# A change to a kernel

A Trainium2 kernel in Tile for eight cores. Each change is traced through the code before it is run; then its result is given, and at the end why.

## The reference

~~~python
import math
import jax, jax.numpy as jnp
from jax import lax
import numpy as np
D_MODEL = 1024
BATCH = 1
SEQ = 2048
DEPTH = 1
CHUNK = 64
Q_BLOCK = 128
HEAD_DIM = 64
D_MIX = D_MODEL
A_HEADS = 8
A_WIDTH = A_HEADS * HEAD_DIM
A_KV_DIM = HEAD_DIM
IDX_HEADS = 4
IDX_DIM = 64
TOPK_MAX = 256
B_HEADS = 8
B_KV_HEADS = 2
B_GROUP = B_HEADS // B_KV_HEADS
B_WIDTH = B_HEADS * HEAD_DIM
WINDOW = 128
WIN_CHUNKS = WINDOW // CHUNK
N_ALIBI = A_HEADS + B_HEADS
ALPHA = (2 * DEPTH) ** 0.25
BETA = (8 * DEPTH) ** -0.25
LN_EPS = 1e-5
SPLITS = (A_WIDTH, A_KV_DIM, A_KV_DIM, A_WIDTH, IDX_HEADS * IDX_DIM, IDX_DIM, IDX_HEADS,
          B_WIDTH, B_KV_HEADS * HEAD_DIM, B_KV_HEADS * HEAD_DIM, B_WIDTH)
IN_COLS = sum(SPLITS)
V_SLICES = (2, 9)
kernel_name = "hybrid_dsa_swa_sink_deepnorm"
def alibi_slopes(n):
    return np.array([2.0 ** (-8.0 * (i + 1) / n) for i in range(n)], dtype=np.float32)
def layer_norm(x, g, b):
    xf = x.astype(jnp.float32)
    mu = jnp.mean(xf, axis=-1, keepdims=True)
    var = jnp.mean(jnp.square(xf - mu), axis=-1, keepdims=True)
    y = (xf - mu) * lax.rsqrt(var + LN_EPS)
    return (y * g.astype(jnp.float32) + b.astype(jnp.float32)).astype(x.dtype)
def sparse_indexed_attention(qa, ka, va, qi, ki, wi, slopes):
    bn, L, _ = qa.shape
    k_top = min(TOPK_MAX, L // 4)
    n_blk = L // Q_BLOCK
    q_b = qa.reshape(bn, n_blk, Q_BLOCK, A_HEADS, HEAD_DIM).transpose(1, 0, 2, 3, 4)
    qi_b = qi.reshape(bn, n_blk, Q_BLOCK, IDX_HEADS, IDX_DIM).transpose(1, 0, 2, 3, 4)
    w_b = wi.reshape(bn, n_blk, Q_BLOCK, IDX_HEADS).transpose(1, 0, 2, 3)
    key_chunk = jnp.arange(L) // CHUNK
    idx_scale = IDX_HEADS ** -0.5 * IDX_DIM ** -0.5
    attn_scale = HEAD_DIM ** -0.5
    slopes = jnp.asarray(slopes)
    def one_block(args):
        blk, q_blk, qi_blk, w_blk = args
        t = blk * Q_BLOCK + jnp.arange(Q_BLOCK)
        t_chunk = t // CHUNK
        dots = jnp.einsum('bqhd,bsd->bqhs', qi_blk, ki).astype(jnp.float32)
        score = jnp.einsum('bqh,bqhs->bqs', w_blk.astype(jnp.float32) * idx_scale,
                           jax.nn.relu(dots))
        visible = key_chunk[None, :] <= t_chunk[:, None]
        score = jnp.where(visible[None], score, -jnp.inf)
        _, idx = lax.top_k(score, k_top)
        k_sel = jax.vmap(lambda kk, ii: kk[ii])(ka, idx)
        v_sel = jax.vmap(lambda vv, ii: vv[ii])(va, idx)
        logits = jnp.einsum('bqhd,bqkd->bqhk', q_blk, k_sel).astype(jnp.float32) * attn_scale
        dist = jnp.abs(t[None, :, None] - idx).astype(jnp.float32)
        logits = logits - slopes[None, None, :, None] * dist[:, :, None, :]
        valid = (idx // CHUNK) <= t_chunk[None, :, None]
        logits = jnp.where(valid[:, :, None, :], logits, -jnp.inf)
        p = jax.nn.softmax(logits, axis=-1).astype(v_sel.dtype)
        return jnp.einsum('bqhk,bqkd->bqhd', p, v_sel)
    out = lax.map(one_block, (jnp.arange(n_blk), q_b, qi_b, w_b))
    return out.transpose(1, 0, 2, 3, 4).reshape(bn, L, A_WIDTH)
def sink_window_attention(qb, kb, vb, sinks, slopes):
    bn, L, _ = qb.shape
    nc = L // CHUNK
    q = qb.reshape(bn, nc, CHUNK, B_KV_HEADS, B_GROUP, HEAD_DIM)
    k = kb.reshape(bn, nc, CHUNK, B_KV_HEADS, HEAD_DIM)
    v = vb.reshape(bn, nc, CHUNK, B_KV_HEADS, HEAD_DIM)
    pad = ((0, 0), (WIN_CHUNKS - 1, 0), (0, 0), (0, 0), (0, 0))
    kp = jnp.pad(k, pad)
    vp = jnp.pad(v, pad)
    k_band = jnp.concatenate([kp[:, j:j + nc] for j in range(WIN_CHUNKS)], axis=2)
    v_band = jnp.concatenate([vp[:, j:j + nc] for j in range(WIN_CHUNKS)], axis=2)
    logits = jnp.einsum('bcqkgd,bcskd->bckgqs', q, k_band).astype(jnp.float32) * HEAD_DIM ** -0.5
    chunk_ids = jnp.arange(nc)[:, None]
    q_pos = chunk_ids * CHUNK + jnp.arange(CHUNK)[None, :]
    k_pos = (chunk_ids - (WIN_CHUNKS - 1)) * CHUNK + jnp.arange(WINDOW)[None, :]
    dist = jnp.abs(q_pos[:, :, None] - k_pos[:, None, :]).astype(jnp.float32)
    sl = jnp.asarray(slopes).reshape(B_KV_HEADS, B_GROUP)
    logits = logits - sl[None, None, :, :, None, None] * dist[None, :, None, None, :, :]
    valid = k_pos >= 0
    logits = jnp.where(valid[None, :, None, None, None, :], logits, -jnp.inf)
    sink = jnp.broadcast_to(sinks.astype(jnp.float32).reshape(1, 1, B_KV_HEADS, B_GROUP, 1, 1),
                            logits.shape[:-1] + (1,))
    p = jax.nn.softmax(jnp.concatenate([logits, sink], axis=-1), axis=-1)[..., :-1]
    out = jnp.einsum('bckgqs,bcskd->bcqkgd', p.astype(v_band.dtype), v_band)
    return out.reshape(bn, L, B_WIDTH)
def hybrid_mixer(x, w_in, w_out, sinks):
    proj = jnp.einsum('bld,dc->blc', x, w_in)
    offsets = [int(o) for o in np.cumsum(SPLITS)[:-1]]
    qa, ka, va, ga, qi, ki, wi, qb, kb, vb, gb = jnp.split(proj, offsets, axis=-1)
    slopes = alibi_slopes(N_ALIBI)
    ya = sparse_indexed_attention(qa, ka, va, qi, ki, wi, slopes[0::2])
    yb = sink_window_attention(qb, kb, vb, sinks, slopes[1::2])
    y = jnp.concatenate([ya * jax.nn.silu(ga), yb * jax.nn.silu(gb)], axis=-1)
    return jnp.einsum('blc,cd->bld', y, w_out)
def setup_float32(seed: int = 0) -> dict:
    key = jax.random.key(0)
    k_x, k_in, k_out, k_sink, k_g, k_b = jax.random.split(key, 6)
    x = jax.random.normal(k_x, (BATCH, SEQ, D_MODEL), jnp.float32)
    col_scale = np.concatenate([np.full((s,), BETA if i in V_SLICES else 1.0, np.float32)
                                for i, s in enumerate(SPLITS)])
    w_in = (jax.random.normal(k_in, (DEPTH, D_MODEL, IN_COLS), jnp.float32)
            * (D_MODEL ** -0.5) * jnp.asarray(col_scale))
    w_out = jax.random.normal(k_out, (DEPTH, D_MIX, D_MODEL), jnp.float32) * (D_MIX ** -0.5) * BETA
    sinks = jax.random.normal(k_sink, (DEPTH, B_HEADS), jnp.float32) * 0.5
    ln_g = 1.0 + 0.02 * jax.random.normal(k_g, (DEPTH, D_MODEL), jnp.float32)
    ln_b = 0.02 * jax.random.normal(k_b, (DEPTH, D_MODEL), jnp.float32)
    return {"x": x, "w_in": w_in, "w_out": w_out, "sinks": sinks, "ln_g": ln_g, "ln_b": ln_b}
def reference_float32(x, w_in, w_out, sinks, ln_g, ln_b):
    for layer in range(DEPTH):
        y = hybrid_mixer(x, w_in[layer], w_out[layer], sinks[layer])
        x = layer_norm(ALPHA * x + y, ln_g[layer], ln_b[layer])
    return x
_drawn_inputs = setup_float32
def setup_float32(seed=0):
    import zlib
    import numpy as np
    out = dict(_drawn_inputs(seed))
    spreads = {}
    factors = {}
    for name, (base, spread) in spreads.items():
        noise = np.random.default_rng([zlib.crc32(name.encode()), seed]).standard_normal(out[name].shape)
        drawn = base * np.exp(spread * noise) if base else spread * noise
        out[name] = __import__('jax').numpy.asarray(drawn.astype(out[name].dtype))
    for name, factor in factors.items():
        out[name] = (out[name] * factor).astype(out[name].dtype)
    return out
def setup_inputs():
    return {k: jnp.asarray(v).astype(jnp.bfloat16) for k, v in setup_float32(0).items()}
def reference(**inputs):
    out = reference_float32(**{k: v.astype(jnp.float32) for k, v in inputs.items()})
    return jax.tree.map(lambda v: v.astype(jnp.bfloat16), out)
~~~

## The kernel

This version passes the check below. Parts that the changes do not touch are left out, as marked.

~~~python
import math
from statistics import NormalDist
import numpy as np
import ml_dtypes
import concourse.bass as bass
import concourse.tile as tile
from concourse import mybir
from concourse.kernels.custom_comms.mesh import tile_mesh_einops_device
from concourse.libnrt import PhysicalAddress, get_dma_mask_from_physical
from concourse.replica_groups import logical_to_physical_core_id
BF = mybir.dt.bfloat16
F32 = mybir.dt.float32
# ... lines 13 to 34 left out
def host_consts():
    ident = np.eye(128, dtype=np.float32)
# ... lines 37 to 91 left out
    tie = np.zeros((18, 2048), np.float32)
    tie[0] = -((s + 1) // 128 * 128)
    tie[1] = -((s + 1) % 128)
    tsel = np.zeros((18, 128), np.float32)
    tsel[0:2] = EPSZ
    for c in range(16):
        tie[2 + c] = np.where(s // 64 > 16 + c, NEG, 0.0)
# ... lines 99 to 110 left out
    return dict(ident=ident.astype(bf), perm=perm.astype(bf), alq=alq.reshape(8, 8, 2048).astype(bf), alk=alk.astype(bf),
                e2=e2.reshape(8, 128, 128).astype(bf), eb=eb.reshape(8, 128, 64).astype(bf),
                vis=vis, tab=tab.reshape(128, 16), tie=tie.astype(bf), tsel=tsel.astype(bf), hide=hide.reshape(128, 512).astype(bf), sm=sm,
                tq=tq, ebl=ebl, pos=s.astype(np.float32)[None])
def kernel(tc, ins, outs):
# ... lines 116 to 122 left out
    with (
# ... lines 124 to 127 left out
        tc.psum_pool(name="psl", bufs=2) as PSL,
        tc.psum_pool(name="pso", bufs=1) as PSO,
        nc.allow_low_precision("bf16"),
    ):
        def psa():
            return PSA.tile([128, 512], F32, name="ps")
        def psl():
            return PSL.tile([128, 2, 512], F32, name="pl")
# ... lines 136 to 147 left out
        ident = P.tile([128, 128], BF, name="ident")
        perm = P.tile([128, 128], BF, name="perm")
        nc.sync.dma_start(out=ident[:], in_=C["ident"][:, :])
# ... lines 151 to 162 left out
        qa = P.tile([128, 8, 256], BF, name="qa")
        R1 = P.tile([128, 8, 2, 256], BF, name="R1")
        nc.sync.dma_start(out=R1[64:72, :, 1, :], in_=C["alk"].rearrange("a (r c) -> a r c", r=8))
        nc.sync.dma_start(out=qa[64:72, :, :], in_=C["alq"][bass.ds(pid, 1), :, :].rearrange("o a (h q) -> (o a) h q", h=8))
# ... lines 167 to 179 left out
        w_qb = loadbig(1476)
# ... lines 181 to 204 left out
        tie = P.tile([128, 2048], BF, name="tie")
        nc.vector.memset(tie[:], 0.0)
        nc.gpsimd.dma_start(out=tie[0:18, :], in_=C["tie"][:, :])
# ... lines 208 to 218 left out
        for j in range(3):
            nc.gpsimd.tensor_tensor(skn[:, 0:1], skn[:, 0:1], skn[:, j + 1:j + 2], ALU.add)
        for t in range(2):
            nc.gpsimd.tensor_scalar(Z[:, t, 4:5], skn[:, 0:1], 4.0, None, ALU.add)
# ... lines 223 to 227 left out
        def keep_warm(n, ps):
            for _ in range(n):
                nc.tensor.matmul(ps, lhsT=fuel[:, 0:128], rhs=fuel[:], start=True, stop=True)
        keep_warm(10, psa()[:])
        xkT = early[:, 2048:4096].rearrange("p (k c) -> p k c", k=8)
        xqT = P.tile([128, 8, 256], BF, name="xqT")
        def xpose(src, dst, idn):
            for t in range(2):
                pt = psbf()
                for k in range(8):
                    nc.tensor.transpose(pt[:, k, :], src[:, t, 128 * k:128 * k + 128], idn[:])
                if t == 0:
                    nc.vector.tensor_copy(dst[:, :, 0:128], pt)
                else:
                    nc.vector.tensor_copy(dst[:, 0:4, 128:256], pt[:, 0:4, :])
                    nc.scalar.copy(dst[:, 4:8, 128:256], pt[:, 4:8, :])
# ... lines 244 to 246 left out
        xpose(xk, xkT, ident)
# ... lines 248 to 255 left out
        with tc.collective(replica_groups=GROUP, shared_outs=[R1[0:64]], sems=1) as cg:
            n1 = cg.remote_dma_broadcast_einops(R1[0:64].rearrange("p r a c -> p r (a c)"), S1[:].rearrange("p a c -> p (a c)"),
                                                remote_sem=cg.sems[0], repeat="R p f -> S p R f")
# ... lines 259 to 266 left out
            for t in (1, 0):
# ... lines 268 to 272 left out
                for h in range(4):
                    eng = nc.vector if t == 1 else nc.gpsimd
                    dgi = eng.tensor_scalar(dg[:, t, h, :], ident[:], wi[:, t, h:h + 1], None, ALU.mult)
# ... lines 276 to 301 left out
        def exchange2():
            with tc.collective(replica_groups=GROUP, shared_outs=[R2[:]], sems=1) as cg:
                n2 = cg.remote_dma_broadcast_einops(R2[:], S2[:], remote_sem=cg.sems[0], repeat="R p f -> S p R f")
# ... lines 305 to 314 left out
        def score_dots(t, sc):
            R = W.tile([128, 4, 512], BF, name="R")
            first = None
            for g in range(2):
                ps2 = psl()
# ... lines 320 to 328 left out
        def score_sum(t, sc, R):
            ps = psa()
            nc.tensor.matmul(ps[:], lhsT=tsel[:], rhs=tie[:, 512 * sc:512 * sc + 512], start=True, stop=False)
# ... lines 332 to 336 left out
            else:
                nc.vector.tensor_tensor(dst.rearrange("p (c s) -> p c s", s=64), ps[:].rearrange("p (c s) -> p c s", s=64),
                                        vis[:, 8 * sc:8 * sc + 8].unsqueeze(2).broadcast_to([128, 8, 64]), ALU.add)
            if sc <= t:
                nc.vector.bn_stats(bs[:, t, sc, :], ps[:])
        def proj_qa(po):
            for m in range(4):
                projT(po[:, m // 2, 256 * (m % 2):256 * (m % 2) + 256], lambda k: w_qa[:, k, 128 * m:128 * m + 128], xqT)
        def evict_qa(po, u, v, eng):
            eng(qa[0:64, 4 * u + 2 * v:4 * u + 2 * v + 2, :], po[64 * u:64 * u + 64, v].rearrange("p (b q) -> p b q", b=2), 0.125)
# ... lines 347 to 349 left out
        def wide():
            return PSO.tile([128, 2, 512], F32, name="O")
        def proj_qb():
            po = wide()
            proj_heads(po, w_qb)
            return po
        def proj_heads(po, w):
            for m in range(4):
                projT(po[:, m // 2, 256 * (m % 2):256 * (m % 2) + 256], lambda k: w[:, k, 128 * m:128 * m + 128], xqA)
        def evict_qb(po, kv, u, eng):
            eng(qb[64 * kv:64 * kv + 64, :, kv, u::2, :].rearrange("p c m i -> p m c i"),
                po[64 * u:64 * u + 64, kv, :].rearrange("p (m c i) -> p m c i", m=2, i=8), 0.125)
        gA = P.tile([128, 2, 512], BF, name="gA")
        gB = P.tile([128, 4, 256], BF, name="gB")
        silus = []
        def proj_ga():
            po = wide()
# ... lines 367 to 371 left out
        def silu(dst, po):
            silus.append(nc.scalar.activation(dst[:].rearrange("p a b -> p (a b)"), po[:].rearrange("p a b -> p (a b)"), ACTF.Silu))
        def cs(n):
            return n
        Pb = P.tile([128, 32, 64], BF, name="Pb")
        ones = P.tile([128, 64], BF, name="ones")
        nc.gpsimd.memset(ones[:], 1.0)
        vbS = P.tile([128, 16, 128], BF, name="vbS")
        def shift_vb():
            for a in range(2):
                o = 256 + 196 * a + 65
                nc.sync.dma_start(out=vbS[64:128].rearrange("p (r a) d -> p a r d", a=2)[:, a],
                                    in_=R2[0:64, :, o:o + 128])
            nc.gpsimd.memset(vbS[0:64, 0, :], 0.0)
            nc.sync.dma_start(out=vbS[0:64].rearrange("p (r a) d -> p a r d", a=2)[:, 1],
                                in_=R2[64:128, :, 256 + 65:256 + 65 + 128])
            nc.sync.dma_start(out=vbS[0:64].rearrange("p (r a) d -> p a r d", a=2)[:, 0, 1:8],
                                in_=R2[64:128, 0:7, 452 + 65:452 + 65 + 128])
        yB = P.tile([128, 32, 4, 8], BF, name="yB")
        es = P.tile([128, 4, 8], F32, name="es")
        def window_logits(g):
            ps = psa()
            for u in range(8):
                n = 8 * g + u
                c = cs(n)
                if c == 0:
                    nc.tensor.matmul(ps[:, 64 * u:64 * u + 64], lhsT=R2[:, 0, 0:128], rhs=qb[:, n],
                                     start=True, stop=True)
                    continue
                s0 = 64 * (c - 1)
                r0, o0 = s0 // 256, s0 % 256
                if o0 + 128 <= 256:
                    nc.tensor.matmul(ps[:, 64 * u:64 * u + 64], lhsT=R2[:, r0, o0:o0 + 128], rhs=qb[:, n],
                                     start=True, stop=True)
                else:
                    nc.tensor.matmul(ps[0:64, 64 * u:64 * u + 64], lhsT=R2[:, r0, 192:256], rhs=qb[:, n],
                                     start=True, stop=True)
                    nc.tensor.matmul(ps[64:128, 64 * u:64 * u + 64], lhsT=R2[:, r0 + 1, 0:64], rhs=qb[:, n],
                                     start=True, stop=True)
            return ps
        def window_exp(g, ps):
            pe_ = W.tile([128, 8, 64], BF, name="pe_")
            nc.scalar.activation(pe_[:].rearrange("p a b -> p (a b)"), ps[:], ACTF.Exp)
            return pe_
        def window_mult(g, pe_):
            nc.vector.tensor_tensor(Pb[:, 8 * g:8 * g + 8, :], pe_[:], eb[:].unsqueeze(1).broadcast_to([128, 8, 64]),
                                    ALU.mult)
            if g == 0:
# ... lines 420 to 426 stand in the diff
        def window_first_exp(ps0):
            nc.scalar.activation(pe0[64:128, :], ps0[64:128, 0:64], ACTF.Exp)
        def window_sums(g, po, pl):
            for u in range(16):
                n = 16 * g + u
                c = cs(n)
                for kv in range(2):
                    if c % 2 == 1:
                        vv = vb_blk((c - 1) // 2, kv)
                    else:
                        vv = vbS[:, c // 2, 64 * kv:64 * kv + 64]
                    for w in range(2):
                        nc.tensor.matmul(po[64 * w:64 * w + 64, 32 * u + 16 * kv:32 * u + 16 * kv + 16], lhsT=vv,
                                         rhs=Pb[:, n, 32 * kv:32 * kv + 32].rearrange("p (m w i) -> p w m i", w=2, i=8)[:, w],
                                         start=True, stop=True, skip_group_check=True)
            for w in range(2):
                nc.tensor.matmul(pl[64 * w:64 * w + 64, :], lhsT=ones[:],
                                 rhs=Pb[:, 16 * g:16 * g + 16, :].rearrange("p n (m w i) -> p w n m i", w=2, i=8)[:, w],
                                 start=True, stop=True, skip_group_check=True)
            ls = W1.tile([128, 16, 4, 8], F32, name="ls")
            rc = W1.tile([128, 512], F32, name="rc")
            return po, pl, ls, rc
        wsum = [P.tile([128, 1], F32, name="wsum%d" % t) for t in range(2)]
        def window_ls(w, t):
            nc.vector.scalar_tensor_tensor(w[2][:].rearrange("p c j i -> p c (j i)"), w[1].rearrange("p (c s) -> p c s", c=16), 0.0,
                                           es[:].rearrange("p j i -> p (j i)").unsqueeze(1).broadcast_to([128, 16, 32]), ALU.add, ALU.add,
                                           accum_out=wsum[t][:])
            nc.gpsimd.tensor_scalar(Z[:, t, 3:4], wsum[t][:], 1e19, None, ALU.is_gt)
        def window_recip(w):
            rc = w[3]
            after_table(nc.scalar.activation(rc[:], w[2][:].rearrange("p c j i -> p (c j i)"), ACTF.Ln))
            nc.scalar.activation(rc[:], rc[:], ACTF.Exp, scale=-1.0)
        def window_out(g, w):
            tmp = W1.tile([128, 512], F32, name="tmp")
            nc.vector.scalar_tensor_tensor(tmp[:], w[0], 1.0 / ALPHA, w[3][:], ALU.mult, ALU.mult)
            nc.gpsimd.tensor_tensor(yB[:, 16 * g:16 * g + 16],
                                    tmp[:].rearrange("p (c j i) -> p c j i", j=4, i=8),
                                    gB[:, :, 128 * g:128 * g + 128].rearrange("p j (c i) -> p c j i", i=8), ALU.mult)
        PB = [P.tile([128, 7168], BF, name="early"), P.tile([128, 4096], BF, name="big0"),
              P.tile([128, 4096], BF, name="big1"), P.tile([128, 8192], BF, name="big2")]
        NQ = [[128 - 16 * max(0, b - 8 * t) for b in range(8 * t + 8)] for t in range(2)]
        off = {}
        for t in range(2):
            o = u = 0
            for b in range(8 * t + 8):
                if t == 1 and b in (0, 4, 8):
# ... lines 473 to 478 left out
        def attn_logits(t, b, masked):
            nq = NQ[t][b]
            ps2 = psl()
            for g in range(2):
                lv = ps2[:, g, 0:4 * nq].rearrange("p (h q) -> p h q", h=4)
                nc.tensor.matmul(lv, lhsT=R1[0:72, b // 2, 1, 128 * (b % 2):128 * (b % 2) + 128],
                                 rhs=qa[0:72, 4 * g:4 * g + 4, 128 * t:128 * t + nq], start=True, stop=not masked)
                if masked:
                    nc.tensor.matmul(lv, lhsT=sel[t][:, 128 * b:128 * b + 128], rhs=hide[:, :, 0:nq], start=False, stop=True)
            return ps2
        def attn_exp(t, b, ps2):
            nq = NQ[t][b]
            nc.scalar.activation(Pv(t, b).rearrange("p (g h) q -> p g (h q)", g=2), ps2[:, :, 0:4 * nq], ACTF.Exp)
            if b >= 8 * t:
                nc.gpsimd.tensor_tensor(Pv(t, b)[:, :, nq - 16:nq], Pv(t, b)[:, :, nq - 16:nq], e2[:], ALU.mult)
# ... lines 494 to 500 left out
        V = nc.vector
# ... lines 502 to 517 left out
        def count(x_):
            nc.scalar.activation(junka[:], Sc[1][:], ACTF.Sign, bias=x_[:, 0, 1:2], scale=-1.0, accum_out=cS)
            V.tensor_scalar(junkd[:], Sc[0][:], x_[:, 0, 0:1], None, ALU.is_ge, ALU.add, accum_out=cA)
        def b2(m):
            return m.unsqueeze(1).broadcast_to([128, 2, 2])
        def search_stats():
# ... lines 524 to 528 left out
            V.tensor_scalar(sg.bitcast(I32), sg.bitcast(I32), 0x1FBD1DF5, None, ALU.add)
            TT(lin, tab[:, 0:3, :], sg.unsqueeze(1).broadcast_to([128, 3, 2]), ALU.mult)
            TT(lin, lin, mv[:, :, 0].unsqueeze(1).broadcast_to([128, 3, 2]), ALU.add)
# ... lines 532 to 552 left out
        def zeros_last():
            count_act(cz[2], Sc[1][:, 1024:2048], 0, 1)
            V.tensor_scalar(junkd[:], Sc[1][:, 1024:2048], tab[:, 7, 1:2], None, ALU.is_ge, ALU.add, accum_out=cz[3])
        def zeros_early():
            for u, pt in enumerate((X[1], PZ)):
                V.scalar_tensor_tensor(pt[:, 1, 0:1], cz[4 + u], -0.5, tab[:, 6, 0:1], ALU.mult, ALU.add)
                V.scalar_tensor_tensor(pt[:, 1, 1:2], cz[u], -0.5, tab[:, 6, 1:2], ALU.mult, ALU.add)
        def search_init(lin, x0):
            V.scalar_tensor_tensor(PZ[:, 1, 1:2], cz[3], -512.0, PZ[:, 1, 1:2], ALU.add, ALU.add)
            V.scalar_tensor_tensor(X[1][:, 1, 1:2], cz[2], -0.5, X[1][:, 1, 1:2], ALU.mult, ALU.add)
# ... lines 563 to 577 left out
        def search_pass(it, bg):
            G = nc.gpsimd if it > 0 else V
            x_, xp = X[it % 2], X[(it + 1) % 2]
            f, fp = x_[:, 1, :], xp[:, 1, :]
            last = it == NP - 1
            count(x_)
            if it == 0:
                search_bracket(sst[0])
            else:
                if not last:
                    G.tensor_scalar(x75, xp[:, 0, :], CLIP, None, ALU.mult)
                    G.tensor_scalar(m2[:, 0, :], fp, 0.0, None, ALU.is_gt)
                    G.tensor_scalar(m2[:, 1, :], fp, 0.0, None, ALU.is_le)
                G.tensor_tensor(e_, fp, fp, ALU.mult)
                G.tensor_scalar(m3, e_, 16.0, None, ALU.is_le)
            if not last:
                G.tensor_tensor(t_, fp, tab[:, 4, :], ALU.subtract)
                G.tensor_tensor(w_, x_[:, 0, :], xp[:, 0, :], ALU.subtract)
                G.tensor_scalar(sg_, w_, 0.0, 2 * DELTA, ALU.is_gt, ALU.mult)
                G.tensor_tensor(kd, t_, sg_, ALU.add)
                G.tensor_scalar(x25, x_[:, 0, :], 1.0 - CLIP, None, ALU.mult)
                if it > 0:
                    V.copy_predicated(SB, m2, b2(x75))
                G.tensor_tensor(HL, SB, b2(x25), ALU.add)
            bg()
            if it > 0:
                V.copy_predicated(E, b2(m3), xp)
            def diff(t, raw, sc):
                c = slice(t, t + 1)
                if not last:
                    V.scalar_tensor_tensor(d_[t], raw, -sc, kd[:, c], ALU.mult, ALU.add)
                V.scalar_tensor_tensor(f[:, c], raw, sc, tab[:, 3, c], ALU.mult, ALU.add)
            def ratio(t):
                V.reciprocal(d_[t], d_[t])
                TT(p_[t], f[:, t:t + 1], w_[:, t:t + 1], ALU.mult)
            def step(t):
                V.scalar_tensor_tensor(p_[t], p_[t], d_[t], x_[:, 0, t:t + 1], ALU.mult, ALU.add)
            def clip(t):
                V.tensor_scalar(xp[:, 0, t:t + 1], p_[t], HL[:, 0, t:t + 1], HL[:, 1, t:t + 1], ALU.max, ALU.min)
            diff(0, cA, 1.0)
            if last:
                diff(1, cS, -0.5)
                remember(x_)
            else:
                ratio(0)
                diff(1, cS, -0.5)
                step(0)
                ratio(1)
                step(1)
# ... lines 627 to 634 stand in the diff
        c16 = P.tile([128, 16], F32, name="c16")
        def pen(h):
            sl = slice(1024 * h, 1024 * h + 1024)
            nc.scalar.activation(Wt[1][:, sl], Sc[1][:, sl], ACTF.Relu, bias=nE[:, 1:2], scale=PEN)
        jj, sb = st("jj", [2]), st("sb", [2])
        def search_check():
            nc.gpsimd.tensor_scalar(jj, E[:, 1, :], -1.0, 4.25, ALU.mult, ALU.add)
            nc.gpsimd.tensor_scalar(jj, jj, 12582912.0, -12582912.0, ALU.add, ALU.add)
            nc.gpsimd.tensor_tensor(sb, E[:, 1, :], E[:, 1, :], ALU.mult)
            nc.gpsimd.tensor_scalar(sb, sb, 16.0, None, ALU.is_gt)
            nc.gpsimd.tensor_tensor(sb, sb, tab[:, 5, :], ALU.mult)
            nc.gpsimd.tensor_scalar(Z[:, :, 2], sb, 0.0, 1.0, ALU.max, ALU.min)
        def extract_T(t):
            V.tensor_copy(cat[:, t, 0:1], E[:, 0, t:t + 1])
            T, o9 = st("T%d" % t, [1]), st("o9%d" % t, [9])
            V.scalar_tensor_tensor(o9, sm[:, 2:11], jj[:, t:t + 1], cat[:, t, :], ALU.is_equal, ALU.mult, accum_out=T)
            TT(T, T, tab[:, 5, t:t + 1], ALU.min)
            for u in range(t + 1):
# ... lines 653 to 662 stand in the diff
            nq = NQ[t][b]
            for p_, h in enumerate(HO):
                nc.tensor.matmul(O[h // 4][0:nq, 65 * (h % 4):65 * (h % 4) + 65], lhsT=Pv(t, b)[:, p_, :],
                                 rhs=va_blk(b), start=(start and h % 4 == 0), stop=stop,
                                 skip_group_check=True)
        every = [[[nc.dram_tensor("every%d%d%d" % (e, t, u), [16, 7, 8, 512], BF) for u in range(2)] for t in range(2)] for e in range(2)]
        lc = [P.tile([128, 8], F32, name="lc%d" % t) for t in range(2)]
        junk4 = P.tile([128, 4], F32, name="junk4")
        def normalise(t, O):
            ygs = []
            rl = W.tile([128, 8], F32, name="rl")
            Ovs = [O[g][:, 0:260].rearrange("p (h e) -> p h e", e=65) for g in range(2)]
            for g in range(2):
                V.tensor_scalar(lc[t][:, 4 * g:4 * g + 4], Ovs[g][:, :, 64], 1e-30, 1e30, ALU.max, ALU.min)
            V.reciprocal(rl[:], lc[t][:])
            for g in range(2):
                ya = W1.tile([128, 4, 64], F32, name="ya%d" % g)
                yg = W.tile([128, 256], BF, name="yg%d" % g)
                TT(ya[:], Ovs[g][:, :, 0:64], rl[:, 4 * g:4 * g + 4].unsqueeze(2).broadcast_to([128, 4, 64]), ALU.mult)
                V.scalar_tensor_tensor(yg[:], ya[:].rearrange("p h e -> p (h e)"), 1.0 / ALPHA,
                                       gA[:, t, 256 * g:256 * g + 256], ALU.mult, ALU.mult)
                ygs.append(yg)
            for g in range(2):
                V.scalar_tensor_tensor(junk4[:], Ovs[g][:, :, 64], 0.0, lc[t][:, 4 * g:4 * g + 4], ALU.add, ALU.not_equal,
                                       accum_out=Z[:, t, g:g + 1])
            return ygs
        bad = P.tile([16, 4], F32, name="bad")
        bads = P.tile([16, 8, 4], F32, name="bads")
        flag = P.tile([16, 1], I32, name="flag")
        ones16 = P.tile([128, 16], F32, name="ones16")
        nc.gpsimd.memset(ones16[:], 1.0)
        nc.gpsimd.memset(bad[:], 0.0)
        def share_flag(O, cc):
            ps = O[0][0:16, 300:310]
            nc.tensor.matmul(ps, lhsT=ones16[:], rhs=Z[:].rearrange("p t c -> p (t c)"), start=True, stop=True, skip_group_check=True)
            V.reduce_max(bad[:, 0:1], ps, axis=AX.X)
            return cc.remote_dma_broadcast_einops(bads[:], bad[:], remote_sem=cc.sems[4], repeat="R p f -> S p R f")
        def any_flag(n, cc):
            cc.wait_inc(cc.sems[4], n, acquire=[bads[:]])
            V.reduce_max(flag[:], bads[:].rearrange("p r c -> p (r c)"), axis=AX.X)
            return nc.values_load(flag[0:1, 0:1], engines=[ENG.PE, ENG.DVE, ENG.Activation, ENG.Pool])
        def recompute(t, po, Op, S_):
            nk, nb, fl = NK[t], NK[t] // 128, "p a b -> p (a b)"
            V.tensor_copy(Wt[t][:], Sc[t][:])
            for _ in range(32):
                V.max(c16[:, 0:8], Wt[t][:])
                V.match_replace(out=Wt[t][:], in_to_replace=c16[:, 0:8], in_values=Wt[t][:], imm_value=-3e38)
            V.tensor_scalar(sel[t][:], Wt[t][:], -1e38, None, ALU.is_gt)
            V.scalar_tensor_tensor(sel[t][:], Sc[t][:], -1e17, sel[t][:], ALU.is_lt, ALU.max)
# ... lines 712 to 721 left out
            for n0 in range(16 * t, 16 * t + 16, 4):
# ... lines 723 to 731 left out
                TT(Lw, S_[0:64, 0, :].rearrange("p (c s) -> p c s", c=4), ebl[:].unsqueeze(1).broadcast_to([64, 4, 128]), ALU.add)
# ... lines 733 to 740 left out
                TT(lw[:], lw[:], ew[:], ALU.add)
                V.reciprocal(lw[:], lw[:])
                TT(Pw, Lw, b4(lw), ALU.mult)
                for u in range(4):
                    nc.tensor.transpose(tr_[:, u, :], Pw[:, u, :], ident[0:64, 0:64])
                V.tensor_copy(Pb[:, n0:n0 + 4, :], tr_[:, 0:4, :])
            window_sums(t, S_[:, 0, :], S_[:, 1, :])
            for j in range(4):
                V.scalar_tensor_tensor(yBT[t][:, j, :].rearrange("p (c i) -> p c i", i=8),
                                       S_[:, 0, :].rearrange("p (c j i) -> p c j i", j=4, i=8)[:, :, j, :], 1.0 / ALPHA,
                                       gB[:, j, 128 * t:128 * t + 128].rearrange("p (c i) -> p c i", i=8), ALU.mult, ALU.mult)
            out_first(t, po)
            D = Wt[0][:] if t == 0 else Sc[1][:]
            L = Wt[1][:, 0:nk]
# ... lines 755 to 761 left out
            for h in range(8):
                for u in range(t + 1):
                    sl = slice(1024 * u, 1024 * u + 1024)
                    for v in range(2):
                        nc.tensor.matmul(S_[:, v, :], lhsT=qa[0:64, HO.index(h), 128 * t:128 * t + 128],
                                         rhs=R1[0:64, 4 * u + 2 * v:4 * u + 2 * v + 2, 1, :], start=True, stop=True)
                    V.scalar_tensor_tensor(L[:, sl], D[:, sl], -float(SLA[h]), S_[:].rearrange(fl), ALU.mult, ALU.add)
                V.scalar_tensor_tensor(L, sel[t][:], -1e30, L, ALU.mult, ALU.add)
                V.reduce_max(mx[:], L, axis=AX.X)
                V.tensor_scalar(mx[:], mx[:], -1.0, None, ALU.mult)
                nc.scalar.activation(Pn, L, ACTF.Exp, bias=mx[:], accum_out=l1[:])
                trs = S_[:].rearrange(fl).bitcast(BF).rearrange("p (k c) -> p k c", c=128)
                for b in range(nb):
                    nc.tensor.transpose(trs[:, b, :], Pn[:, 128 * b:128 * b + 128], ident[:])
# ... lines 776 to 785 left out
        def out_first(t, po):
            for n2 in range(2):
                sl = slice(512 * n2, 512 * n2 + 512)
                nc.tensor.matmul(po[n2], lhsT=ident[:], rhs=xq[:, t, sl], start=True, stop=False)
                for k in range(4):
                    nc.tensor.matmul(po[n2], lhsT=yBT[t][:, k, :], rhs=wo[:, 4 + k, sl], start=False, stop=False)
        def out_transpose(ygs, pl):
            pts, yTs = [], []
            for g in range(2):
                pt = pl[:, g, :].bitcast(BF).rearrange("p (k c) -> p k c", k=8)
                for k in range(2):
                    nc.tensor.transpose(pt[:, k, :], ygs[g][:, 128 * k:128 * k + 128], perm[:])
                pts.append(pt)
# ... lines 799 to 809 left out
        def layer_norm(t, po):
            sd = W.tile([128, 2, 6], F32, name="sd")
            for n2 in range(2):
                V.bn_stats(sd[:, n2, :], po[n2])
            mv = W.tile([128, 2], F32, name="mv")
            V.bn_aggr(mv[:], sd[:])
            rs = W.tile([128, 1], F32, name="rs")
            after_table(nc.scalar.activation(rs[:], mv[:, 1:2], ACTF.Ln, bias=zc[:, 3:4]))
            nc.scalar.activation(rs[:], rs[:], ACTF.Exp, scale=-0.5)
            nm = W.tile([128, 1], F32, name="nm")
            V.scalar_tensor_tensor(nm[:], mv[:, 0:1], -1.0, rs[:], ALU.mult, ALU.mult)
            yn = [W1.tile([128, 512], BF, name="yn%d" % u) for u in range(2)]
            yo = [W.tile([128, 512], BF, name="yo%d" % u) for u in range(2)]
            for n2 in range(2):
                sl = slice(512 * n2, 512 * n2 + 512)
                nc.scalar.activation(yn[n2][:], po[n2], ACTF.Identity, bias=nm[:], scale=rs[:])
                TT(yn[n2][:], yn[n2][:], lg[:, sl], ALU.mult)
                TT(yo[n2][:], yn[n2][:], lb[:, sl], ALU.add)
            return yo
        def ship(t, yo, cc, again=None):
            for arm in tc.SwitchCoreId([mybir.EngineType.Pool] + ([mybir.EngineType.SP] if again is None else []), n=512):
                if again is None:
                    send(t, yo, cc, arm, every[0], 0)
                else:
                    with tc.If(again > 0):
                        for v in range(2):
                            send(v, yo[v], cc, arm, every[1], 5)
        def send(t, yo, cc, arm, ev, s0):
# ... lines 838 to 841 left out
            masks = [get_dma_mask_from_physical(phys[q], phys[0]) for q in range(8)]
            if rank == 0:
                if t == 0 and s0 == 0:
                    cc.wait_entry_barrier(synchronizes=[e[:, :, :, :] for x_ in every for ee in x_ for e in ee])
                for u in range(2):
                    q.dma_start(out=ov[t, :, :, 0, 512 * u:512 * u + 512], in_=yo[u][:])
                for u in range(2):
                    cc.wait_inc(cc.sems[s0 + 2 * t + u], sum(m.bit_count() for m in masks[1:]), acquire=[ev[t][u][:, :, :, :]])
                    q.dma_start(out=oh[t, :, 8:64, 512 * u:512 * u + 512], in_=ev[t][u].rearrange("c r i d -> c (r i) d"))
            else:
                to = PhysicalAddress.from_phys(phys[0], node_id=arm.node_id_4)
                for u in range(2):
                    cc.remote_dma(ev[t][u][:, rank - 1, :, :], yo[u][:], remote_sem=cc.sems[s0 + 2 * t + u], pid=to.pnc,
                                  routing_id=to.rid, dma_engine_mask=masks[rank])
        yBT = [P.tile([128, 4, 128], BF, name="yBT%d" % t) for t in range(2)]
        def wfin(t):
            nc.gpsimd.tensor_copy(yBT[t][:].rearrange("p j (c i) -> p j c i", i=8),
                                  yB[:, 16 * t:16 * t + 16].rearrange("p c j i -> p j c i"))
        ENG = mybir.EngineType
        NOSYNC = mybir.DependencyInfo(mybir.DependencyClass.NoSync, mybir.DependencyReason.DATA)
        table = []
        def load_table():
            p = nc.scalar.preload_act_table_set("natural_log_exp_and_others")
            for i in silus:
                tc.add_manual_dep(p.ins, i.ins.name, NOSYNC, reason="tables")
            table.append(p)
        def after_table(i):
            tc.add_manual_dep(i.ins, table[0].ins.name, NOSYNC, reason="tables")
        with tc.manual_schedule(engines={ENG.PE, ENG.DVE, ENG.Activation}):
            order = [(1, 0), (1, 1), (0, 0), (0, 1), (1, 2), (1, 3)]
            Rs, L, S, WL = {}, {}, {}, {}
            for n, (t, sc) in enumerate(order):
                Rs[n], f = score_dots(t, sc)
                if n == 0:
                    for d in bulk:
                        tc.add_manual_dep(d.ins, f.ins.name, SYNC, reason="bulk loads behind the first exchange")
                if n == 3:
                    zeros_b()
                if n == 4:
                    sst = search_stats()
                if n == 5:
                    zeros_a()
                if n > 0:
                    score_sum(*order[n - 1], Rs[n - 1])
            score_sum(*order[5], Rs[5])
            zeros_last()
            values_proj()
# ... lines 889 to 968 stand in the diff
                acts(it)
            V.tensor_scalar(nE, E[:, 0, :], -PEN, None, ALU.mult)
            V.tensor_scalar(Wt[0][:], Sc[0][:], E[:, 0, 0:1], -1e30, ALU.is_ge, ALU.mult)
            pen(1)
            pen(0)
            search_check()
            TT(Wt[0][:], Sc[0][:], Wt[0][:], ALU.add)
# ... lines 976 to 990 stand in the diff
            V.max(cat[:, 1, 1:9], c16[:])
            extract_T(1)
            O = [psa()[:], psa()[:]]
            def masked(t, b):
                attn_exp(t, b, attn_logits(t, b, True))
            masked(0, 0)
            masked(0, 1)
            for b in range(2, 8):
                masked(0, b)
                attn_pv(0, O, b - 2, b == 2, False)
            mask_T()
            attn_pv(0, O, 6, False, False)
# ... lines 1003 to 1029 stand in the diff
                keep_warm(2, tr[:, 0, :])
                yT = out_transpose(yg, wide())
                nf = share_flag(O, cc)
                out_second(po, yT)
                yo = layer_norm(1, po)
                ship(1, yo, cc)
                again = any_flag(nf, cc)
                yo2 = [[PB[1][:, 1024 * t + 512 * u:1024 * t + 512 * u + 512] for u in range(2)] for t in range(2)]
                with tc.If(again > 0):
                    Op, S_ = psa(), wide()
                    for t in range(2):
                        po = [psl()[:, 0, :], psl()[:, 0, :]]
                        recompute(t, po, Op[:], S_)
                        for u, y in enumerate(layer_norm(t, po)):
                            V.tensor_copy(yo2[t][u][:], y[:])
                ship(2, yo2, cc, again)
~~~

## The check

Each version is built for the chip and then run in the instruction-level simulator with its race detector on. The run must end, and the outputs must be finite and agree with the reference within bounds. A version can fail by a data race, a semaphore race, a deadlock, NaN or inf, wrong values, a read of memory that it has not written, or a refusal by the build. The simulator fills memory that was never written with NaN and refuses most reads of bytes that still belong to an earlier tile. Tile gives a tile its slot at its first write; tiles of one tag take their slots in the order in which the code first writes them, while other ready work may be reordered; a deadlock over slots is found when the kernel is built. The race detector takes semaphore waits and drains, with what follows from them, as order. Queue order serves between TensorE's matmuls and transposes, except in the row-tile case below; on another engine it does not order a compute instruction's write after an earlier compute instruction's read, whatever the distance. It also counts as data races, when nothing orders them, two engines on one PSUM bank and 32-partition quadrant, reads included; two matmuls from different row tiles of one tiling mode into one bank and quadrant; and two Pool instructions in which different Q7 cores both read or both write the same 16 partitions, the cores being counted from each operand's start partition. A wait on an engine's compute instruction covers its earlier compute instructions. Most reads of SBUF or PSUM bytes last written under another tensor's name are refused, padding included.

## Change 1, to the kernel above

~~~diff
--- before.py
+++ after.py
@@ -420,7 +420,7 @@
                 nc.vector.memset(Pb[0:64, 0, :], 0.0)
                 nc.vector.tensor_tensor(Pb[64:128, 0, :], pe0[64:128, :], eb[64:128, :], ALU.mult)
         def window_first():
-            ps0 = wide()[:, 0, :]
+            ps0 = psl()[:, 0, :]
             nc.tensor.matmul(ps0[64:128, 0:64], lhsT=R2[:, 0, 0:64], rhs=qb[:, 0], start=True, stop=True)
             return ps0
         pe0 = P.tile([128, 64], BF, name="pe0")
@@ -627,8 +627,9 @@
                 clip(1)
                 clip(0)
         sel = [P.tile([128, NK[t]], BF, name="sel%d" % t) for t in range(2)]
-        NM = 7
-        mT = P.tile([128, NM, 128], BF, name="mT")
+        NM = 4
+        NX = 8
+        mT = tie[:, 0:1024].rearrange("p (b q) -> p b q", b=NX)
         Wt = [P.tile([128, NK[t]], F32, name="Wt%d" % t) for t in range(2)]
         cat = P.tile([128, 2, 9], F32, name="cat")
         nE = st("nE", [2])
@@ -653,10 +654,10 @@
                 sl = slice(1024 * u, 1024 * u + 1024)
                 V.tensor_scalar(sel[t][:, sl], Sc[t][:, sl], T, None, ALU.is_lt)
         def mask_T():
-            pt = psl()[:, 0, :].bitcast(BF).rearrange("p (k c) -> p k c", k=8)
-            for b in range(NM):
-                nc.tensor.transpose(pt[:, b, :], sel[1][:, 128 * b:128 * b + 128], ident[:])
-            V.tensor_scalar(mT[:], pt[:, 0:NM, :], -1.0, 1.0, ALU.mult, ALU.add)
+            pv = psl()[:, 0, :].bitcast(BF).rearrange("p (k c) -> p k c", k=8)
+            for b in range(NX):
+                nc.tensor.transpose(pv[:, b, :], sel[1][:, 128 * b:128 * b + 128], ident[:])
+            V.tensor_scalar(mT, pv, -1.0, 1.0, ALU.mult, ALU.add)
         def attn_mult(b):
             TT(Pv(1, b), Pv(1, b), mT[:, b, :].unsqueeze(1).broadcast_to([128, 8, 128]), ALU.mult)
         def attn_pv(t, O, b, start, stop):
@@ -889,80 +890,70 @@
             exchange2()
             shift_vb()
             zeros_early()
+            S["q"] = psl()
+            proj_heads(S["q"], w_qb)
             gb_ = psl()
             proj_heads(gb_, w_gb)
-            S["q"] = psl()
-            proj_heads(S["q"], w_qb)
             ga_ = proj_ga()
             search_init(*sst)
             def before(it):
-                if it == 1:
-                    S["qa"] = psl()
-                    proj_qa(S["qa"])
-                elif it == 3:
+                if it == 2:
                     WL[0] = window_logits(0)
                     WL[1] = window_logits(1)
                     WL["f"] = window_first()
-                elif it == 6:
-                    L[0] = attn_logits(1, 0, False)
-                    L[1] = attn_logits(1, 1, False)
+                elif it == 3:
+                    S["qa"] = psl()
+                    proj_qa(S["qa"])
             mul, mulv = nc.scalar.mul, V.tensor_scalar_mul
             PW = {}
             def acts(it):
                 if it == 0:
-                    silu(gB, gb_)
-                elif it == 1:
                     evict_qb(S["q"], 1, 0, mul)
                     evict_qb(S["q"], 1, 1, mul)
+                elif it == 1:
+                    evict_qb(S["q"], 0, 0, mul)
+                    evict_qb(S["q"], 0, 1, mul)
                 elif it == 2:
+                    silu(gB, gb_)
+                elif it == 3:
                     silu(gA, ga_)
                     load_table()
-                elif it == 3:
+                elif it == 4:
                     PW[0] = window_exp(0, WL[0])
                     WL[2] = window_logits(2)
                     window_first_exp(WL["f"])
                     PW[1] = window_exp(1, WL[1])
                     WL[3] = window_logits(3)
-                elif it == 4:
+                elif it == 5:
                     PW[2] = window_exp(2, WL[2])
                     PW[3] = window_exp(3, WL[3])
                     after_table(nc.scalar.activation(es[:], skc[:].unsqueeze(2).broadcast_to([128, 4, 8]), ACTF.Exp))
                     ww = wide()
                     S["w"] = window_sums(0, ww[:, 0, :], ww[:, 1, :])
-                elif it == 5:
+                elif it == 6:
                     evict_qa(S["qa"], 0, 0, mul)
+                    window_recip(S["w"])
+                elif it == 7:
                     evict_qa(S["qa"], 0, 1, mul)
+                    evict_qa(S["qa"], 1, 0, mul)
+                    evict_qa(S["qa"], 1, 1, mul)
                     S["w1"] = window_sums(1, psa()[:], psa()[:])
-                elif it == 6:
-                    window_recip(S["w"])
-                    attn_exp(1, 0, L[0])
-                    L[2] = attn_logits(1, 2, False)
-                elif it == 7:
-                    attn_exp(1, 1, L[1])
-                    L[3] = attn_logits(1, 3, False)
+                    L[0] = attn_logits(1, 0, False)
+                    L[1] = attn_logits(1, 1, False)
                     ww = wide()
                     S["po"] = [ww[:, 0, :], ww[:, 1, :]]
                     out_first(0, S["po"])
             def dves(it):
-                if it == 1:
-                    evict_qb(S["q"], 0, 0, mulv)
-                elif it == 2:
-                    evict_qb(S["q"], 0, 1, mulv)
-                elif it == 3:
-                    evict_qa(S["qa"], 1, 0, mulv)
-                elif it == 4:
+                if it == 5:
                     window_mult(0, PW[0])
                     window_mult(1, PW[1])
-                elif it == 5:
-                    window_mult(2, PW[2])
-                    window_mult(3, PW[3])
-                    evict_qa(S["qa"], 1, 1, mulv)
                 elif it == 6:
                     window_ls(S["w"], 0)
                 elif it == 7:
                     window_out(0, S["w"])
                     wfin(0)
-                    window_ls(S["w1"], 1)
+                    window_mult(2, PW[2])
+                    window_mult(3, PW[3])
             for it in range(NP):
                 before(it)
                 search_pass(it, lambda: dves(it))
@@ -976,15 +967,16 @@
             for h in (1, 0):
                 sl = slice(1024 * h, 1024 * h + 1024)
                 nc.gpsimd.tensor_tensor(Wt[1][:, sl], Sc[1][:, sl], Wt[1][:, sl], ALU.subtract)
-            window_recip(S["w1"])
             V.max(cat[:, 0, 1:9], Wt[0][:])
             keep_warm(4, S["w1"][1])
-            for b in range(2, NM):
+            for b in range(NM):
                 attn_exp(1, b, L[b])
                 if b + 2 < NM:
                     L[b + 2] = attn_logits(1, b + 2, False)
             extract_T(0)
+            window_ls(S["w1"], 1)
             V.max(c16[:, 8:16], Wt[1][:, 1024:2048])
+            window_recip(S["w1"])
             window_out(1, S["w1"])
             wfin(1)
             V.max(c16[:, 0:8], Wt[1][:, 0:1024])
@@ -1003,27 +995,31 @@
             attn_pv(0, O, 7, False, True)
             yg = normalise(0, O)
             with tc.collective(replica_groups=GROUP, shared_outs=[e[:, :, :, :] for x_ in every for ee in x_ for e in ee] + [bads[:]], sems=9) as cc:
-                masked(1, 7)
-                masked(1, 8)
                 for b in range(NM):
                     attn_mult(b)
+                L[NM] = attn_logits(1, NM, False)
+                attn_exp(1, NM, L[NM])
+                attn_mult(NM)
                 yT = out_transpose(yg, psl())
-                masked(1, 9)
-                masked(1, 10)
+                L[NM + 1] = attn_logits(1, NM + 1, False)
+                attn_exp(1, NM + 1, L[NM + 1])
+                attn_mult(NM + 1)
                 out_second(S["po"], yT)
                 O = [psa()[:], psa()[:]]
-                seq = [0, 7, 1, 8, 2, 9, 3, 10, 4, 11, 5, 12, 6, 13, 14, 15]
                 done = 0
-                for b in range(11, 16):
-                    masked(1, b)
-                    for c in seq[done:done + 2]:
+                for b in range(NM + 2, 16):
+                    attn_exp(1, b, attn_logits(1, b, b >= NX))
+                    if b < NX:
+                        attn_mult(b)
+                    for c in range(done, b - 2):
                         attn_pv(1, O, c, c == 0, False)
-                    done += 2
-                yo = layer_norm(0, S["po"])
-                ship(0, yo, cc)
+                    done = b - 2
+                    if b == 10:
+                        yo = layer_norm(0, S["po"])
+                        ship(0, yo, cc)
                 po = [psl()[:, 0, :], psl()[:, 0, :]]
                 out_first(1, po)
-                for c in seq[done:]:
+                for c in range(done, 16):
                     attn_pv(1, O, c, False, c == 15)
                 tr = wide()
                 yg = normalise(1, O)
~~~

### Trace

1. Hunks in the diff's order.
 - 420: `window_first` takes its PSUM from `psl()` (tag `pl`, 2 slots of 2 banks) instead of `wide()` (tag `O`, 1 slot).
 - 627: `NM` goes from 7 to 4, `NX = 8` is new, and `mT` becomes a view of `tie[:, 0:1024]`.
 - 653: `mask_T` transposes 8 blocks and writes all of `mT`.
 - 889: `S["q"]` is projected before `gb_`. Evictions, silus, window steps and first logits move between iterations, and several DVE evictions become ACT ones. `window_sums(1, ...)` moves from pass 5 to pass 7, and `window_ls(S["w1"], 1)` leaves `dves(7)`.
 - 976: `window_ls(S["w1"], 1)` and `window_recip(S["w1"])` now stand after `extract_T(0)`; the exp loop runs over 4 blocks.
 - 1003: blocks 4 to 7 of t=1 are masked by `attn_mult`, blocks 8 to 15 by `hide`. The value matmuls run in order, and `layer_norm(0)` moves to b == 10.

2. Tag `pl`. Can the third tile start? The order is A = `S["q"]`, B = `gb_`, C = `window_first`, D = `S["qa"]`, E and F = `L[0]`, `L[1]`. A's readers are the four `evict_qb` calls in `acts(0)` and `acts(1)`; C is first written in `before(2)`. B is read by `silu(gB, gb_)` in `acts(2)`; D is written in `before(3)`. C is read by `window_first_exp` in `acts(4)`, so E finds that slot free in `acts(7)`. D's last reads are the three `evict_qa` calls that open `acts(7)`, before F's matmul. Each reader stands earlier than the next tile's first write, so no slot cycle arises here.

3. Tag `O`. `ga_` is read by `silu(gA, ga_)` in `acts(3)`; the next `wide()` is written by `window_sums(0)` in `acts(5)`. Its last reader is `window_out(0, S["w"])` in `dves(7)`, and `S["po"]` is written later, in `acts(7)`. `S["po"]` is last read by `layer_norm(0)` at b == 10, and `tr = wide()` follows the loop. Closed.

4. Tag `ps`. `WL[0]` and `WL[1]` are written in `before(2)` and read by the exps in `acts(4)`, each ahead of the logits that replace it. `WL[2]` and `WL[3]` are read in `acts(5)`; `window_sums(1, psa()[:], psa()[:])` takes both slots in `acts(7)`. They must live until `window_ls` has read `pl` and `window_out(1)` has read `po`. `O = [psa()[:], psa()[:]]` comes after both.

5. Are operands ready at their new places? `window_logits(0)` needs both kv halves of `qb`; all four evictions end in `acts(1)`. `window_sums(0)` needs `Pb` entries 0 to 15, from `window_mult(0)` and `window_mult(1)` in `dves(5)`. `window_sums(1)` needs entries 16 to 31, from `dves(7)`, ahead of `acts(7)`. `attn_logits(1, 0, False)` needs all of `qa`, finished just above it. `PW[0]` and `PW[1]` are consumed in `dves(5)` before `PW[2]` and `PW[3]` are made in `acts(5)`, so no more than two are live, as before. `load_table()` follows both silus.

6. The projection order. Whether the weight loads share slots so that `w_qb` must follow `w_gb` depends on lines left out (`loadbig`). Nothing printed shows such a cycle.

7. `mT` on `tie`. The last reads of `tie` are the `score_sum` matmuls, long before `mask_T`. It is the same tile under the same name, and Tile records the write after read. The transposes fill 8 × 128 bf16 = 2048 bytes, one bank, which `bitcast(BF)` of 512 fp32 gives. Unit-step even rows keep every pair an aligned word, the case the Trainium skill's PSUM page describes as landing each element at its own address. `V.tensor_scalar(mT, pv, ...)` reads PSUM on DVE and writes SBUF, which is legal.

8. What happens to the denominators of the second window group? `window_sums(1, psa()[:], psa()[:])` returns `po, pl, ls, rc`, so `S["w1"][1]` is `pl`, the full `[128, 512]` tile. In `acts(7)` the matmuls with `lhsT=ones[:]` write the sums of `Pb` there, 64 partitions at a time. After the loop stands the unchanged line `keep_warm(4, S["w1"][1])`, whose body is `nc.tensor.matmul(ps, lhsT=fuel[:, 0:128], rhs=fuel[:], start=True, stop=True)`. Each of the four calls overwrites all 128 partitions and 512 columns. By the Trainium skill's PSUM page a matmul with `first_mm` overwrites the data it names, so nothing of the sums survives.

9. Was `pl` already dead at that point? Before the change it was: `window_ls(S["w1"], 1)` ran in `dves(7)`, so the tile was scratch by then. After the change the only reader of `pl` is `window_ls(S["w1"], 1)`, now below `extract_T(0)`, which is below `keep_warm`. Could an engine order save it, with DVE reading first? No: the dependency is traced in program order, so the DVE read is a read after the last `keep_warm` matmul and waits for it. Tile synchronises this correctly, so no race is reported; it simply delivers the fuel product.

10. Following the value. `window_ls` computes `fuel^T fuel` plus `es` into `ls`. `window_recip` takes `Ln` and then `Exp` with scale -1, giving the reciprocal of that instead of the true sum. `window_out(1, S["w1"])` multiplies `po` by it into `yB[:, 16:32]`, and `wfin(1)` and `out_first(1, po)` carry it to the output. This reaches all eight B heads for the second 128 rows of every core, half the sequence.

11. Could the fallback repair it? `window_ls` sets `Z[:, t, 3:4]` only where `wsum` exceeds 1e19, and the true sums no longer enter that test. A fuel of moderate size leaves the flag at zero, so `tc.If(again > 0)` is not taken on this account. The filling of `fuel` is in lines left out. A constant fill gives a product of at least zero, so `Ln` stays finite; a fill with mixed signs could make `Ln` of a negative number and NaN. No printed line suggests the second.

12. The tail. `attn_mult(0..3)` follows `mask_T`; blocks 4 and 5 are multiplied after their exps, 6 and 7 inside the loop. At b = 6 the trips are c = 0..3, at b = 7 c = 4, at b = 10 c = 7, at b = 15 c = 12, then 13, 14, 15. Each block is used once, after its exp, with `start` at c == 0 and `stop` at 15. For b below 8, `NQ[1][b]` is 128, matching the broadcast mask. `po` takes both `pl` slots only after the last logits. No fault appears.

13. Weighing. The overwrite of `pl` by `keep_warm` before its only read is certain on every schedule, and is ordered, hence no race. The slot walks show no deadlock in the printed lines. The forecast is finite but wrong values in the second row block of each core, with a smaller chance of NaN through `Ln` or of a build-time cycle in unseen weight slots.

Verdict before the run: it gives wrong values (chance of passing: 4 in 100).

### Result

The version gave wrong values.

~~~text
AssertionError: relative error 7.888902e-01 > 2e-2
assert 0.7888902391562572 < 0.02
~~~

## Trying a fix

Steps 8 to 10 found this fault: the relative error 7.888902e-01 against 2e-2 fits wrong second-group denominators in half the rows. `window_ls(S["w1"], 1)` must read before `keep_warm` writes; moving `keep_warm(4, S["w1"][1])` below it keeps the postponed read where the change put it.

~~~diff
--- before.py
+++ after.py
@@ -969,5 +969,4 @@
                 nc.gpsimd.tensor_tensor(Wt[1][:, sl], Sc[1][:, sl], Wt[1][:, sl], ALU.subtract)
             V.max(cat[:, 0, 1:9], Wt[0][:])
-            keep_warm(4, S["w1"][1])
             for b in range(NM):
                 attn_exp(1, b, L[b])
@@ -976,4 +975,5 @@
             extract_T(0)
             window_ls(S["w1"], 1)
+            keep_warm(4, S["w1"][1])
             V.max(c16[:, 8:16], Wt[1][:, 1024:2048])
             window_recip(S["w1"])
~~~

`window_ls` now reads the sums of `Pb`, and Tile makes the four warming matmuls wait for that read. Later steps read only `po`, `ls` and `rc`. The TensorE wait depends on `extract_T(0)`, which needs only logits and exps already issued, so no cycle arises; the tile is released before `O` is first written by `attn_pv`. No space is added. What remains is a second value fault hidden by the first, perhaps in a left-out use of `tie`. Chance of passing: 90 in 100.

The patched version passed the check.

The run confirms the cure; the patched version was not run on a chip. The warming matmuls give up their place ahead of the four exps and now wait for `window_ls`. By the code, putting `window_ls(S["w1"], 1)` above the old line should also serve; that was not run. One reading in the forecast is false: `extract_T(0)` does not need "logits and exps already issued"; its printed lines read `E`, `cat`, `jj`, `tab`, `sm` and `Sc[0]`.

## Why change 1 failed

By the Trainium skill's PSUM page, a matmul with `first_mm` overwrites the elements it writes, whatever value is still wanted there. The kernel before the change has the same `keep_warm` line, but `window_ls(S["w1"], 1)` ran in `dves(7)`, earlier in program order, so the tile was scratch by then. A chip would execute the failing order and give wrong values too; that follows from the code and was not run.

The trace in hindsight. The forecast of the trace was right. Steps 8, 9 and 10 are the deciding ones, and they hold.

Step 4 took two slots for tag `ps` without saying why, and that pool's line is left out, but the printed lines bear it out: the tags `pl` and `O` take 6 of the 8 PSUM banks, and `O = [psa()[:], psa()[:]]` needs two `ps` tiles at once.

Steps 6 and 11 rested on left-out lines, `loadbig` and the filling of `fuel`. The result settles step 11's doubt: the failure was reported as a finite relative error, not NaN. The failing version built and ran, and the patched version, which keeps its weight order, passed, so the deadlock doubt of step 6 is settled as well.

To carry over. When a read of a tile is moved later, look for every write to that tile between its old and its new place. Filler matmuls that use a PSUM tile as scratch, such as clock-warming ones, count among these writes.
